# Hybrid attention step with product-key expert feed-forward, prompt and sample tokens

A Trainium2 kernel in raw Bass, and a series of changes to it. Each change is traced through the code, then its result is given.

The kernel runs one layer step over four prompt tiles of 128 tokens and one tile of eight sample tokens. `layout()` builds one plan of positions, and the gather, scalar, tensor and vector engines each walk it in order, doing their own share of the pieces. `sync` issues its loads and stores in a hand-written order outside the plan. Attention scores use banks 0 and 1 and their transposed probabilities banks 2 and 3, and most other PSUM pieces alternate between banks 4 and 5 by their `MISC` index, with `full` and `free` counts ordering writer and reader. Expert rows are gathered into rings `U` and `V`, whose reuse is ordered by `u_landed`, `u_used`, `v_landed` and `v_used`.

## The inputs

The reference program's inputs, by name, type and shape:

~~~text
x_prompt: float32 [1, 512, 1024]
x_sample: float32 [8, 1, 1024]
cache_a_k: float32 [1, 8, 2048, 8, 64]
cache_a_v: float32 [1, 8, 2048, 8, 64]
cache_b_k: float32 [1, 8, 128, 2, 64]
cache_b_v: float32 [1, 8, 128, 2, 64]
norm_mix: float32 [1, 1024]
w_in: float32 [1, 1024, 4352]
w_branch_a: float32 [1, 512, 1024]
w_branch_b: float32 [1, 512, 1024]
w_out: float32 [1, 1024, 1024]
sink_b: float32 [1, 8]
norm_ffn: float32 [1, 1024]
w_peer_q: float32 [1, 1024, 2048]
peer_sub_keys: float32 [1, 2, 128, 128]
peer_u: float32 [1, 16384, 1024]
peer_v: float32 [1, 16384, 1024]
norm_final: float32 [1024]
~~~

## The kernel

This version passes the check below. Parts that the changes do not touch are left out, as marked.

~~~python
import numpy as np
import concourse.bass as bass
from concourse import mybir
from contextlib import ExitStack
P = 128
D = 1024
KO = D // P
SEQ, DEC, PAST = 512, 8, 2048
TILES = SEQ // P
SAMPLE = TILES
ALL = TILES + 1
HD, HA, HB, KVB = 64, 8, 8, 2
NH = HA + HB
WA, WB, WK = HA * HD, HB * HD, KVB * HD
QA, KA, VA, QB, KB, VB = 0, WA, 2 * WA, 3 * WA, 3 * WA + WB, 3 * WA + WB + WK
ZW = 3 * WA + WB + 2 * WK
D_IN = ZW + 2 * D
SCALE = HD ** -0.5
NEG = -1e30
EPS = 1e-6
CHUNK = 512
NK, PH, TOPK = 128, 8, 16
SLOTS = PH * TOPK
RECTS = [(0, 1, 16), (1, 1, 8), (2, 2, 5), (4, 4, 3), (8, 8, 1)]
assert all(any(a0 <= a < a0 + na and b < nb for a0, na, nb in RECTS)
           for a in range(TOPK) for b in range(TOPK) if (a + 1) * (b + 1) <= TOPK)
RECTS_AT = [(a, na, nb, sum(m * n for _, m, n in RECTS[:i])) for i, (a, na, nb) in enumerate(RECTS)]
CAND = sum(m * n for _, m, n in RECTS)
LOW = -3e38
FAR = 96
QUAD = 4
GATES = 4 * ALL
SLOT0, LAG = 64, 4
UQ = (TILES * SLOTS + DEC) // QUAD
PROMPT_Q = TILES * SLOTS // QUAD
TILE_Q = SLOTS // QUAD
def head_at(t, h):
    return 34 + 3 * h if t == 0 else SLOT0 + 22 + 25 * (t - 1) + 3 * h
def layout():
    plan = [[] for _ in range(SLOT0 + UQ + LAG + 6)]
    def put(x, *piece):
        plan[x].append(piece)
    for q in range(UQ + LAG):
        put(SLOT0 + q, "quad", q)
    for i in range(TILES * NH):
        x = i if i < SLOT0 else SLOT0 + (i - SLOT0) // 2
        t, hd = divmod(i, NH)
        if hd == 0 and t == 0:
            put(x, "gate", 0)
            put(x, "gate", 1)
            put(x, "turned", 0)
            put(x, "gate", 2)
            put(x, "first", 0)
            put(x, "gate", 3)
        elif hd == 0:
            put(x, "turned", t)
            put(x, "post", t - 1)
            put(x, "first", t)
        put(x, "att", t, hd)
        if hd == NH - 1:
            put(x, "end", t)
        if i + 4 < GATES:
            put(x, "gate", i + 4)
        if i < DEC:
            put(x, "sample_qk", i)
        elif i == 8:
            put(x, "sample_soft")
        elif i == 9:
            put(x, "sample_norm")
        elif i == 10:
            put(x, "sample_turn")
        elif 11 <= i < 15:
            put(x, "sample_pv", 2 * (i - 11))
            put(x, "sample_pv", 2 * (i - 11) + 1)
        elif i == 15:
            put(x, "sample_own")
    put(SLOT0, "post", TILES - 1)
    for t, (a, b, c, d, e) in {0: (23, 25, 27, 29, 30), 1: (41, 42, 43, 43, 44), 2: (50, 51, 52, 52, 53),
                               SAMPLE: (54, 55, 56, 56, 57), 3: (65, 66, 67, 67, 68)}.items():
        put(a, "branches", t, 0)
        put(b, "branches", t, 1)
        put(c, "merged", t)
        put(d, "out", t, 0)
        put(e, "out", t, 1)
    for t in range(ALL):
        x = head_at(t, 0)
        put(x - 3, "square", t)
        put(x - 2, "norm", t)
        put(x - 1, "hidden", t)
        for h in range(PH):
            x = head_at(t, h)
            for lag, stage in ((0, "query"), (0, "query_out"), (1, "score"), (1, "score_out"), (2, "lists"), (3, "sums"), (4, "pick"),
                               (5, "weigh")):
                put(x + lag, stage, t, h)
    put(head_at(SAMPLE, PH - 1) + 6, "sample_turn_lists")
    for t in range(TILES):
        for i in range(3):
            put(SLOT0 + (t + 1) * TILE_Q + LAG + i, "finish", t, i)
    for i in range(3):
        put(SLOT0 + UQ + LAG + i, "finish", SAMPLE, i)
    return plan
PLAN = layout()
USES = {"gate": 1, "turned": 4, "post": 2, "sample_soft": 2, "sample_turn": 1, "branches": 2, "merged": 2, "out": 1,
        "hidden": 2, "query": 1, "score": 1, "sample_turn_lists": 2}
MISC = {}
for _pieces in PLAN:
    for _piece in _pieces:
        for _j in range(USES.get(_piece[0], 0)):
            MISC[_piece + (_j,)] = len(MISC)
MISC0 = 5
MIX_ORDER = {t: i for i, t in enumerate((0, 1, 2, SAMPLE, 3))}
EARLY = 24
def ring(slots, buffers):
    where, filled, before, last = [], [], [], {}
    for s in range(slots):
        b = buffers(s)
        where.append(b)
        before.append(last.get(b))
        filled.append(where.count(b))
        last[b] = s
    return where, filled, before
UR, VR = 4, 8
U_AT, U_FILL, U_OLD = ring(TILES * SLOTS + DEC, lambda s: (0, 1, 3)[s % 3] if s < EARLY else s % UR)
V_AT, V_FILL, V_OLD = ring(TILES * SLOTS + DEC, lambda s: s % VR)
def hybrid_step_kernel(nc, x_p, x_s, cak, cav, cbk, cbv, g_mix, w_in, w_a, w_b, w_o, sink, g_ffn, w_pq, subk,
                       pu, pv, g_fin, masks_d, rope_d, sbias_d, ident_d, iota_d,
                       y_p, y_s, akp, avp, bkp, bvp, aks, avs, bks, bvs):
    f32, u32 = mybir.dt.float32, mybir.dt.uint32
    ALU, ACT, AX = mybir.AluOpType, mybir.ActivationFunctionType, mybir.AxisListType
    q_scratch = nc.dram_tensor("q_scratch", (DEC, WA + WB), f32).ap()
    g_scratch = nc.dram_tensor("g_scratch", (DEC, 2 * D), f32).ap()
    hn_scratch = nc.dram_tensor("hn_scratch", (DEC, D), f32).ap()
    with ExitStack() as ctx:
        def sb(name, shape, dt=f32):
            return ctx.enter_context(nc.sbuf_tensor(name, shape, dt))
        KTW, KBTW = (WA // P) * SEQ, KVB * SEQ
        arena = sb("arena", [P, ALL * ZW + KTW + KBTW])
        GT = sb("GT", [P, ALL, 2 * D])
        WR = sb("WR", [P, 16 * D])
        XS = sb("XS", [P, KO * ALL * P])
        PP = sb("PP", [P, 2 * D])
        GF = sb("GF", [P, 2 * D])
        ident = sb("ident", [P, P])
        skT = sb("skT", [P, 2, NK])
        iota = sb("iota", [P, CAND])
# ... lines 146 to 158 left out
        WM = sb("WM", [P, DEC, DEC])
# ... lines 160 to 167 left out
        Z = arena[:, 0:ALL * ZW].rearrange("p (t n) -> p t n", t=ALL)
        KT = arena[:, ALL * ZW:ALL * ZW + KTW].rearrange("p (c n) -> p c n", c=WA // P)
        KBT = arena[:, ALL * ZW + KTW:ALL * ZW + KTW + KBTW].rearrange("p (g n) -> p g n", g=KVB)
        xT = XS[:, :].rearrange("p (k n) -> p k n", k=KO)
        w_ring = [WR[:, i * KO * CHUNK:(i + 1) * KO * CHUNK].rearrange("p (k n) -> p k n", k=KO) for i in range(2)]
        qT = arena[:, SAMPLE * ZW:SAMPLE * ZW + D].rearrange("p (k n) -> p k n", k=KO)
        O = arena[:, SAMPLE * ZW + D:SAMPLE * ZW + 2 * D]
        KD = arena[:, SAMPLE * ZW + 2 * D:SAMPLE * ZW + 2 * D + 4 * HD]
        oT = [Z[:, t, 0:D].rearrange("p (k n) -> p k n", k=KO) for t in range(TILES)]
        Pr = PP[:, 0:D].rearrange("p (a n) -> p a n", a=2)
        PrT = PP[:, D:2 * D].rearrange("p (a n) -> p a n", a=2)
        maskA = GF[:, 0:4 * P]
        maskB = GF[:, 4 * P:6 * P]
        rope = GF[:, 768:768 + ALL * 2 * HD].rearrange("p (t c d) -> p t c d", t=ALL, c=2)
        sbias = GF[0:DEC * HB, 1408:2048]
        KVW = 3 * WA + 2 * WK
        SA = WR[:, 8 * D:16 * D]
        kv = [SA[:, i * KVW:(i + 1) * KVW] for i in range(2)]
        s0 = 2 * KVW
        prod = SA[:, s0:s0 + 3 * WA]
        qbc = [SA[:, s0 + 3 * WA + i * D:s0 + 3 * WA + (i + 1) * D] for i in range(2)]
        s1 = s0 + 3 * WA + 2 * D
        sS = SA[:, s1:s1 + 5 * 64].rearrange("p (c n) -> p c n", c=5)
        sP = SA[0:64, s1 + 320:s1 + 320 + 640]
        sPT = SA[:, s0:s0 + 320].rearrange("p (c n) -> p c n", c=5)
        vals = kv + [SA[:, s0 + 320:s0 + 320 + KVW]]
        w_ab = WR[:, 0:8 * D].rearrange("p (k n) -> p k n", k=8)
        w_out = WR[:, 8 * D:16 * D].rearrange("p (k n) -> p k n", k=KO)
        mT = XS[:, 4 * D:5 * D].rearrange("p (k n) -> p k n", k=KO)
        gate_a = [GT[:, t, 0:D] for t in range(TILES)] + [Z[:, 1, 0:D]]
        gate_b = [GT[:, t, D:2 * D] for t in range(TILES)] + [Z[:, 2, 0:D]]
        hidden, resid = gate_a, gate_b
        w_q0 = GT[:, SAMPLE, :].rearrange("p (k n) -> p k n", k=KO)
        w_q = WR[:, :].rearrange("p (k n) -> p k n", k=KO)
        gfin, gffn = Z[:, 3, D:2 * D], GF[:, D:2 * D]
        hnT = XS[:, 0:D].rearrange("p (k n) -> p k n", k=KO)
        qpT = XS[:, D:D + 512].rearrange("p (b c n) -> p b c n", b=2, c=2)
        Ssc = XS[:, D + 512:2 * D].rearrange("p (b c n) -> p b c n", b=2, c=2)
        eF = GF[:, 768:768 + SLOTS]
        topv = GF[:, 896:960].rearrange("p (b c k) -> p b c k", b=2, c=2)
        topi = GF[:, 960:1024].bitcast(u32).rearrange("p (b c k) -> p b c k", b=2, c=2)
        U = [XS[:, (2 + j) * D:(3 + j) * D] for j in range(3)] + [Z[:, 0, 0:D]]
        V = [arena[:, ALL * ZW + j * D:ALL * ZW + (j + 1) * D] for j in range(3)] + [PP[:, 0:D], PP[:, D:2 * D]]
        V += [Z[:, t, D:2 * D] for t in range(3)]
        diag = [Z[:, j // 2, 2 * D + (j % 2) * P:2 * D + (j % 2 + 1) * P] for j in range(8)]
        hbc = [WR[:, j * D:(j + 1) * D] for j in range(DEC)]
        junk = O
        ss, std, rstd = stats[:, 0:5], stats[:, 5:10], stats[:, 10:15]
        nm, den, rden, es = stats[:, 16:32], stats[:, 32:48], stats[:, 48:64], stats[:, 64:72]
        hss, hstd, hrstd = stats[:, 72:73], stats[:, 73:74], stats[:, 74:75]
        yss, ysum, ystd, yrstd = stats[:, 76:78], stats[:, 78:79], stats[:, 79:80], stats[:, 80:81]
        gsum, grec = stats[:, 82:84], stats[:, 84:86]
        nm_s, den_s, rden_s, es_s = stats[:, 86:88], stats[:, 88:90], stats[:, 92:94], stats[0:64, 94:95]
        epsc = stats[:, 90:91]
        bank = [ctx.enter_context(nc.psum_tensor(f"bank{i}", [P, CHUNK], f32)) for i in range(8)]
        acc = [bank[6:8], bank[2:4]]
        S = {}
        def sem(name):
            S[name] = ctx.enter_context(nc.semaphore(name))
            return S[name]
        full = [sem(f"full{i}") for i in range(8)]
        free = [sem(f"free{i}") for i in range(8)]
        for n in ("x_in", "const_in", "w_in0", "w_in1", "wab_in", "wout_in", "wq_in", "wq0_in", "gffn_in", "gfin_in",
                  "x_zero", "copies", "stat", "std", "rstd", "xs", "rot", "rot_s", "probs", "pv", "onorm", "merged",
                  "x_again", "dve", "kvzero", "q_out", "kv_in0", "kv_in1", "q_in0", "q_in1", "v_in0", "v_in1", "v_in2",
                  "qk", "sP", "sE", "sW", "sO", "sT", "hn", "hstat", "hstd", "u_used", "v_used", "gelu", "w", "diag",
                  "ystat", "ysum", "ystd", "y_out", "gexp_in", "gexp", "chosen", "listed", "gated", "y_ready", "hn_out",
                  "id_in", "es_in", "es_out", "sg", "swm", "tT", "kd", "eps", "g_out", "ga_in", "gb_in"):
            sem(n)
        stored = [sem(f"stored{t}") for t in range(TILES)]
        u_landed = [sem(f"u_landed{j}") for j in range(UR)]
        v_landed = [sem(f"v_landed{j}") for j in range(VR)]
# ... lines 240 to 246 left out
        CHUNK_AT = [QA, KA, VA, QB] + [ZW + c * CHUNK for c in range(4)]
        XLOADS, CONSTS = 16 * ALL, 16 * 14
        Z_ORDER = (SAMPLE, 0, 1, 2, 3)
        def misc_bank(*item):
            return 4 + MISC[item] % 2
        def filled(eng, *item):
            eng.wait_ge(full[misc_bank(*item)], MISC0 + MISC[item] // 2 + 1)
            return bank[misc_bank(*item)]
        def emptied(eng, *item):
            eng.wait_ge(free[misc_bank(*item)], MISC0 + MISC[item] // 2 + 1)
        def nth(t, hd):
            return 5 + 8 * t + hd // 2
        @block.sync
        def _(sp):
# ... lines 261 to 267 left out
            sp.dma_start(w_ring[0], w_in_v[:, :, 0:CHUNK]).then_inc(S["w_in0"], 16)
            sp.dma_start(GF[:, 0:768], masks_d).then_inc(S["const_in"], 16)
            sp.dma_start(GF[:, 768:1408], rope_d).then_inc(S["const_in"], 16)
            sp.dma_start(sbias, sbias_d).then_inc(S["const_in"], 16)
            sp.dma_start(iota[:, :], iota_d.partition_broadcast(P)).then_inc(S["const_in"], 16)
# ... lines 273 to 277 left out
            def copy_a(times=1):
                for _ in range(times):
                    src, dst = copies.pop(0)
                    n = (PAST - 1) * WA // 64
                    sp.dma_start(dst[0:PAST - 1, :].rearrange("s n -> (s n)").rearrange("(a n) -> a n", n=n),
                                 src[1:PAST, :].rearrange("s n -> (s n)").rearrange("(a n) -> a n", n=n)).then_inc(S["copies"], 16)
            def chunk(c):
                sp.dma_start(w_ring[c % 2], w_in_v[:, :, CHUNK_AT[c]:CHUNK_AT[c] + CHUNK]).then_inc(S[f"w_in{c % 2}"], 16)
            def past(k, landed, ca, cb, b):
                sp.dma_start(k[:, 0:WA], ca[b, PAST - P:PAST, :]).then_inc(landed, 16)
                sp.dma_start(k[0:FAR, WA:2 * WA], ca[b, PAST - CHUNK:PAST - P:4, :]).then_inc(landed, 16)
                sp.dma_start(k[0:FAR, 2 * WA:3 * WA], ca[b, 0:PAST - CHUNK:16, :]).then_inc(landed, 16)
                sp.dma_start(k[:, 3 * WA:3 * WA + WK], cb[b, :, :]).then_inc(landed, 16)
            def present(k, landed, na, nb, b):
                sp.dma_start(k[FAR:FAR + 1, WA:2 * WA], na[b, PAST - 1:PAST, :]).then_inc(landed, 16)
                sp.dma_start(k[0:1, 3 * WA + WK:KVW], nb[b, P - 1:P, :]).then_inc(landed, 16)
# ... lines 294 to 323 left out
            for t in range(TILES):
                sp.wait_ge(S["rot"], t + 1)
                rows = slice(t * P, (t + 1) * P)
                sp.dma_start(akp[rows, :], Z[:, t, KA:KA + WA]).then_inc(stored[t], 16)
                sp.dma_start(avp[rows, :], Z[:, t, VA:VA + WA]).then_inc(stored[t], 16)
                if t == TILES - 1:
                    sp.dma_start(bkp, Z[:, t, KB:KB + WK]).then_inc(stored[t], 16)
                    sp.dma_start(bvp, Z[:, t, VB:VB + WK]).then_inc(stored[t], 16)
            for b in range(2, DEC):
                if b in (3, 7):
# ... lines 334 to 342 left out
            for b in range(DEC):
                if b >= 3:
                    sp.wait_ge(S["sO"], b - 2)
                past(vals[b % 3], S[f"v_in{b % 3}"], cav, cbv, b)
                present(vals[b % 3], S[f"v_in{b % 3}"], avs, bvs, b)
                if b == 2:
                    sp.wait_ge(S["sW"], 2)
                    sp.dma_start(gffn, g_ffn.partition_broadcast(P)).then_inc(S["gffn_in"], 16)
            emptied(sp, "gate", GATES - ALL, 0)
            sp.dma_start(g_scratch, GT[0:DEC, SAMPLE, :]).then_inc(S["g_out"], 16)
            filled(sp, "gate", GATES - 1, 0)
            sp.dma_start(w_ab[:, 0:4, :], w_a_v).then_inc(S["wab_in"], 16)
            sp.dma_start(w_ab[:, 4:8, :], w_b_v).then_inc(S["wab_in"], 16)
            sp.wait_ge(S["sO"], DEC)
            sp.dma_start(w_out, w_o_v).then_inc(S["wout_in"], 16)
            sp.wait_ge(S["g_out"], 16)
            def query_weights(h):
                if h:
                    filled(sp, "query", 0, h - 1, 0)
                sp.dma_start(w_q0, w_pq_v[:, :, 2 * h * P:(2 * h + 2) * P]).then_inc(S["wq0_in"], 16)
            def x_again(t):
                sp.wait_ge(S["merged"], 2 * MIX_ORDER[t] + 2)
                n = P if t < TILES else DEC
                sp.dma_start(gate_b[t][0:n, :], x_p[t * P:(t + 1) * P, :] if t < TILES else x_s).then_inc(S["x_again"], 16)
            query_weights(0)
            copy_a(2)
            x_again(0)
            copy_a(len(copies))
            query_weights(1)
            query_weights(2)
            query_weights(3)
            x_again(1)
            sp.dma_start(gate_a[SAMPLE][0:DEC, :], g_scratch[:, 0:D]).then_inc(S["ga_in"], 16)
            query_weights(4)
            query_weights(5)
            query_weights(6)
            x_again(2)
            sp.dma_start(gate_b[SAMPLE][0:DEC, :], g_scratch[:, D:2 * D]).then_inc(S["gb_in"], 16)
            query_weights(7)
            x_again(SAMPLE)
            sp.wait_ge(S["onorm"], 2 * TILES)
            sp.wait_ge(stored[3], 64)
            sp.dma_start(gfin, g_fin.partition_broadcast(P)).then_inc(S["gfin_in"], 16)
            x_again(3)
            filled(sp, "out", 3, 1, 0)
            for c in range(4):
                sp.dma_start(w_q[:, :, c * CHUNK:(c + 1) * CHUNK], w_pq_v[:, :, c * CHUNK:(c + 1) * CHUNK]).then_inc(S["wq_in"], 16)
            def answer(t):
                sp.wait_ge(S["y_ready"], t + 1)
                sp.dma_start(y_p[t * P:(t + 1) * P, :], resid[t]).then_inc(S["y_out"], 16)
            answer(0)
            answer(1)
            sp.wait_ge(S["hn"], ALL)
            sp.dma_start(hn_scratch, hidden[SAMPLE][0:DEC, :]).then_inc(S["hn_out"], 16)
            answer(2)
            sp.wait_ge(S["hn_out"], 16)
            filled(sp, "query", SAMPLE, PH - 1, 0)
            for b in range(DEC):
                sp.dma_start(hbc[b], hn_scratch[b, :].partition_broadcast(P)).then_inc(hb_in[b], 16)
            answer(3)
            sp.wait_ge(S["y_ready"], ALL)
            sp.dma_start(y_s, resid[SAMPLE][0:DEC, :]).then_inc(S["y_out"], 16)
            sp.wait_ge(S["y_out"], 16 * ALL)
            for t in range(TILES):
                sp.wait_ge(stored[t], 32 if t < TILES - 1 else 64)
            sp.wait_ge(S["copies"], 16 * 18)
        @block.gpsimd
        def _(pool):
            nc.gpsimd.memset(GT[:, SAMPLE, 0:D], 0.0).then_inc(S["x_zero"], 1)
            nc.gpsimd.memset(epsc, EPS).then_inc(S["eps"], 1)
            nc.gpsimd.memset(WM[:, :, :], 0.0).then_inc(S["eps"], 1)
            nc.gpsimd.memset(kv[0], 0.0).then_inc(S["kvzero"], 1)
            nc.gpsimd.memset(kv[1], 0.0).then_inc(S["kvzero"], 1)
            def gather(dst, table, idx, landed):
                nc.gpsimd.indirect_dma_start(dst, None, table, bass.IndirectOffsetOnAxis(ap=idx, axis=0))\
                    .then_inc(landed, 16)
            def expert(s):
                if s >= TILES * SLOTS:
                    return idxT[:, s - TILES * SLOTS:s - TILES * SLOTS + 1]
                return e_all[:, s // SLOTS % 2, s % SLOTS:s % SLOTS + 1]
            def fetch_u(s):
                if s == TILES * SLOTS:
                    pool.wait_ge(S["tT"], 1)
                elif s < TILES * SLOTS and s % TOPK == 0:
                    pool.wait_ge(S["chosen"], s // TOPK + 1)
                if s == EARLY:
                    filled(pool, "out", 3, 1, 0)
                if U_OLD[s] is not None:
                    pool.wait_ge(S["u_used"], U_OLD[s] + 1)
                pool.nop(nofuse=True)
                gather(U[U_AT[s]], pu, expert(s), u_landed[U_AT[s]])
            def fetch_v(s):
                if s == 0:
                    pool.wait_ge(S["onorm"], 2 * TILES)
                    for t in range(3):
                        pool.wait_ge(stored[t], 32)
                if V_OLD[s] is not None:
                    pool.wait_ge(S["v_used"], V_OLD[s] + 1)
                pool.nop(nofuse=True)
                gather(V[V_AT[s]], pv, expert(s), v_landed[V_AT[s]])
            for pieces in PLAN:
                for piece in pieces:
                    if piece[0] == "quad":
                        q = piece[1]
                        for j in range(QUAD):
                            if q < UQ:
                                fetch_u(q * QUAD + j)
                            if q >= LAG:
                                fetch_v((q - LAG) * QUAD + j)
        @block.scalar
        def _(act):
# ... lines 454 to 468 left out
            def evac(dst, *item, blocks=4, cols=P):
                b = filled(act, *item)
                nc.scalar.activation(dst, b[:, 0:blocks * P].rearrange("p (k n) -> p k n", n=P)[:, :, 0:cols], ACT.Copy)\
                    .then_inc(free[misc_bank(*item)], 1)
            def exp_scores(t, hd):
                n = (t + 1) * P if hd < HA else min(t + 1, 2) * P
                act.wait_ge(free[hd % 2], nth(t, hd) + 1)
                nc.scalar.activation(Pr[:, hd % 2, 0:n], Pr[:, hd % 2, 0:n], ACT.Exp, bias=nm[:, hd:hd + 1], scale=-1.0,
                                     accum_out=den[:, hd:hd + 1]).then_inc(S["probs"], 1)
            def turn_out(t, hd):
                n = (t + 1) * P if hd < HA else min(t + 1, 2) * P
                act.wait_ge(full[2 + hd % 2], nth(t, hd) + 1)
                if hd >= 2 or t:
                    act.wait_ge(S["pv"], NH * t + hd - 1)
                nc.scalar.activation(PrT[:, hd % 2, 0:n], bank[2 + hd % 2][:, 0:n], ACT.Copy).then_inc(free[2 + hd % 2], 1)
            def quad(q):
# ... lines 485 to 490 left out
                elif q == UQ:
                    act.wait_ge(S["u_used"], TILES * SLOTS + DEC)
                    nc.scalar.activation(sdots[:, 1, :], sdots[:, 0, :], ACT.Gelu).then_inc(S["sg"], 1)
                v = q - LAG
                if 0 <= v < PROMPT_Q:
                    if v == 0:
                        act.wait_ge(S["onorm"], 2 * TILES)
                        act.wait_ge(stored[TILES - 1], 64)
                    act.wait_ge(S["w"], v + 1)
                    for j in range(QUAD):
# ... lines 501 to 505 left out
            for pieces in PLAN:
                for stage, *at in pieces:
# ... lines 508 to 530 left out
                    elif stage == "end":
                        act.wait_ge(S["es_in"], at[0] + 2)
                        nc.scalar.activation(es, es, ACT.Exp).then_inc(S["es_out"], 1)
                    elif stage == "post":
                        t = at[0]
                        act.wait_ge(stored[t], 32 if t < TILES - 1 else 64)
                        evac(oT[t][:, 0:4, :], "post", t, 0)
                        evac(oT[t][:, 4:8, :], "post", t, 1)
                    elif stage == "sample_soft":
                        act.wait_ge(S["sP"], 2)
# ... lines 541 to 561 left out
                    elif stage == "hidden":
                        evac(hnT[:, 0:4, :], "hidden", at[0], 0)
                        evac(hnT[:, 4:8, :], "hidden", at[0], 1)
                    elif stage == "query_out":
                        t, h = at
                        evac(qpT[:, h % 2, :, :], "query", t, h, 0, blocks=2)
                    elif stage == "score_out":
                        t, h = at
                        n = PH * t + h
                        if n >= 2:
                            act.wait_ge(S["listed"], n - 1)
                        evac(Ssc[:, h % 2, :, :], "score", t, h, 0, blocks=2)
                    elif stage == "pick":
                        n, h = PH * at[0] + at[1], at[1]
                        act.wait_ge(S["gexp_in"], n + 1)
                        nc.scalar.activation(gexp[:, h % 2, :], gexp[:, h % 2, :], ACT.Exp, accum_out=gsum[:, h % 2:h % 2 + 1])\
# ... lines 578 to 591 left out
        def _(pe):
            pe.wait_ge(S["id_in"], 32)
            def transpose_x(m):
                pe.wait_ge(S["xs"], m + 1)
                for half in range(2):
                    if m:
                        pe.wait_ge(free[half], m)
                    for k in range(4):
                        col = D + (4 * half + k) * P
                        last = nc.tensor.transpose(bank[half][:, k * P:(k + 1) * P], GT[:, m, col:col + P], ident[:, :])
                    last.then_inc(full[half], 1)
# ... lines 603 to 621 left out
            def take(*item):
                i = MISC[item]
                pe.wait_ge(free[4 + i % 2], MISC0 + i // 2)
                return bank[4 + i % 2], full[4 + i % 2]
            def transposes(src, blocks, *item):
                b, landed = take(*item)
                for k in range(blocks):
                    last = nc.tensor.transpose(b[:, k * P:(k + 1) * P], src[:, k * P:(k + 1) * P], ident[:, :])
                last.then_inc(landed, 1)
            def span(t, hd):
                return (0, t + 1) if hd < HA else (max(t - 1, 0), t + 1)
            def score(t, hd):
                lo, hi = span(t, hd)
                h = hd % 8
                r = slice(HD * (h % 2), HD * (h % 2) + HD)
                pe.wait_ge(free[hd % 2], nth(t, hd))
                keys = KT[r, h // 2, lo * P:hi * P] if hd < HA else KBT[r, h // 4, lo * P:hi * P]
                nc.tensor.matmul(bank[hd % 2][:, 0:(hi - lo) * P], qT[r, (hd // 8) * 4 + h // 2, :], keys,
                                 start=True, stop=True).then_inc(full[hd % 2], 1)
            def turn(t, hd):
                lo, hi = span(t, hd)
                pe.wait_ge(S["probs"], t * NH + hd + 1)
                pe.wait_ge(free[2 + hd % 2], nth(t, hd))
                for k in range(hi - lo):
                    last = nc.tensor.transpose(bank[2 + hd % 2][:, k * P:(k + 1) * P], Pr[:, hd % 2, k * P:(k + 1) * P], ident[:, :])
                last.then_inc(full[2 + hd % 2], 1)
# ... lines 648 to 675 left out
            def quad(q):
                v = q - LAG
                if not 0 <= v < UQ:
                    return
                t = v // TILE_Q
                b, n = acc[t % 2], (P if t < TILES else DEC)
# ... lines 682 to 707 left out
            for pieces in PLAN:
                for stage, *at in pieces:
# ... lines 710 to 727 left out
                    elif stage == "first":
                        t = at[0]
                        pe.wait_ge(S["const_in"], CONSTS)
                        for j in range(4):
                            emptied(pe, "turned", t, j)
                        score(t, 0)
                        score(t, 1)
                    elif stage == "att":
                        t, hd = at
# ... lines 737 to 739 left out
                        if hd + 2 < NH:
                            score(t, hd + 2)
                    elif stage == "end":
                        values(at[0], NH - 1)
                    elif stage == "post":
                        t = at[0]
                        pe.wait_ge(S["onorm"], 2 * t + 2)
                        transposes(O[:, 0:CHUNK], 4, "post", t, 0)
                        transposes(O[:, CHUNK:D], 4, "post", t, 1)
                    elif stage == "sample_soft":
                        pe.wait_ge(S["qk"], DEC)
# ... lines 751 to 768 left out
                    elif stage == "branches":
# ... lines 770 to 774 left out
                        else:
                            emptied(pe, "post", t, 0)
                            emptied(pe, "post", t, 1)
                        outs = oT[t] if t < TILES else oTs
                        for br in range(2):
# ... lines 780 to 805 left out
                    elif stage == "hidden":
# ... lines 807 to 809 left out
                        transposes(hidden[t][:, CHUNK:D], 4, "hidden", t, 1)
                    elif stage == "query":
                        t, h = at
                        if t == 0:
# ... lines 814 to 817 left out
                        emptied(pe, "hidden", t, 1)
                        b, landed = take("query", t, h, 0)
                        for c in range(2):
                            for k in range(KO):
# ... lines 822 to 824 left out
                        last.then_inc(landed, 1)
                    elif stage == "score":
                        t, h = at
                        emptied(pe, "query", t, h, 0)
                        b, landed = take("score", t, h, 0)
                        for c in range(2):
                            last = nc.tensor.matmul(b[:, c * P:(c + 1) * P], qpT[:, h % 2, c, :], skT[:, c, :], start=True, stop=True)
                        last.then_inc(landed, 1)
                    elif stage == "sample_turn_lists":
                        pe.wait_ge(S["gated"], ALL * PH)
                        for i, src in enumerate((eF, gate_all[:, SAMPLE % 2, :])):
                            b, landed = take("sample_turn_lists", i)
                            nc.tensor.transpose(b[:, 0:P], src, ident[:, :]).then_inc(landed, 1)
        @block.vector
        def _(dve):
            V_ = nc.vector
            marks = [0]
            def mark(ins):
                ins.then_inc(S["dve"], 1)
                marks[0] += 1
            def settle():
                dve.wait_ge(S["dve"], marks[0])
# ... lines 847 to 862 left out
            def rotate(t):
                dve.wait_ge(free[2 + t], 5)
                for src, heads in ((QA, 2 * HA), (QB, HB + KVB)):
# ... lines 866 to 868 left out
                    H = HD // 2
# ... lines 870 to 880 left out
            def scored(t, hd):
                lo, hi = (0, t + 1) if hd < HA else (max(t - 1, 0), t + 1)
                n = (hi - lo) * P
                mask = maskA[:, 4 * P - n:4 * P] if hd < HA else maskB[:, 2 * P - n:2 * P]
                dve.wait_ge(full[hd % 2], nth(t, hd) + 1)
                if hd >= 2 or t:
                    dve.wait_ge(full[2 + hd % 2], nth(t, hd))
                V_.tensor_tensor_reduce(out=Pr[:, hd % 2, 0:n], in0=bank[hd % 2][:, 0:n], in1=mask, scale=-SCALE,
                                        scalar=3e38 if hd < HA else nsink[:, hd - HA:hd - HA + 1],
                                        op0=ALU.add, op1=ALU.min, accum_out=nm[:, hd:hd + 1]).then_inc(free[hd % 2], 1)
            def normalise(t, br):
# ... lines 892 to 901 left out
                else:
                    dve.wait_ge(S["probs"], NH * t + 8)
                    if t:
                        filled(dve, "post", t - 1, 0)
                        filled(dve, "post", t - 1, 1)
                mark(V_.reciprocal(rden[:, hs], den[:, hs]))
                settle()
# ... lines 909 to 949 left out
            def sample_norm():
                dve.wait_ge(S["sE"], 2)
                dve.wait_ge(S["es_out"], 1)
                mark(V_.tensor_tensor(den_s[0:64, 1:2], den_s[0:64, 1:2], es_s, ALU.add))
                settle()
                mark(V_.reciprocal(rden_s[0:64, :], den_s[0:64, :]))
                settle()
                V_.tensor_scalar(sP[:, 0:384], sP[:, 0:384], rden_s[0:64, 0:1], None, ALU.mult).then_inc(S["sW"], 1)
                V_.tensor_scalar(sP[:, 384:640], sP[:, 384:640], rden_s[0:64, 1:2], None, ALU.mult).then_inc(S["sW"], 1)
            def sample_own():
                dve.wait_ge(S["sO"], DEC)
                for r in range(2):
                    rows = slice(HD * r, HD * r + HD)
                    src = bank[6][rows, 0:4 * 66].rearrange("p (c x) -> p c x", x=66)[:, :, r:r + 57:8]
                    mark(V_.tensor_copy(oTs[rows, 0:4, :], src))
                    for g in range(KVB):
                        src = bank[6][g * HD:(g + 1) * HD, 256:320].rearrange("p (b h) -> p h b", h=HB)[:, 4 * g + r:4 * g + r + 3:2, :]
                        mark(V_.tensor_copy(oTs[rows, 4 + 2 * g:6 + 2 * g, :], src))
                settle()
                dve.sem_inc(S["sT"], 1)
                dve.sem_inc(free[6], 1)
            def best16(lists):
                dve.nop(nofuse=True)
                for src, val, pos in lists:
                    mark(V_.max(val[:, 0:8], src))
                settle()
                dve.nop(nofuse=True)
                for src, val, pos in lists:
                    mark(V_.max_index(pos[:, 0:8], val[:, 0:8], src))
                settle()
                dve.nop(nofuse=True)
                for src, val, pos in lists:
                    mark(V_.match_replace(src, val[:, 0:8], src, LOW))
                settle()
                dve.nop(nofuse=True)
                for src, val, pos in lists:
                    mark(V_.max(val[:, 8:16], src))
                settle()
                dve.nop(nofuse=True)
                for src, val, pos in lists:
                    mark(V_.max_index(pos[:, 8:16], val[:, 8:16], src))
                settle()
                dve.nop(nofuse=True)
            def lists(t, h):
                emptied(dve, "score", t, h, 0)
                settle()
                best16([(Ssc[:, h % 2, c, :], topv[:, h % 2, c, :], topi[:, h % 2, c, :]) for c in range(2)])
                V_.tensor_copy(topif[:, h % 2, :, :], topi[:, h % 2, :, :]).then_inc(S["listed"], 1)
            def sums(t, h):
                n = PH * t + h
                dve.wait_ge(S["listed"], n + 1)
                dve.nop(nofuse=True)
# ... lines 1002 to 1016 left out
                V_.tensor_tensor(gexp[:, h % 2, :], best[:, h % 2, :], best[:, h % 2, 0:1].to_broadcast([P, TOPK]), ALU.subtract)\
                    .then_inc(S["gexp_in"], 1)
            def pick(t, h):
                settle()
                mark(V_.tensor_copy(bposf[:, :], bpos[:, h % 2, :]))
# ... lines 1022 to 1029 left out
                if t < TILES:
                    if t >= 2:
                        dve.wait_ge(S["v_used"], SLOTS * (t - 2) + TOPK * (h + 1))
                    V_.tensor_copy(e_all[:, t % 2, h * TOPK:(h + 1) * TOPK], eF[:, h * TOPK:(h + 1) * TOPK]).then_inc(S["chosen"], 1)
            def weigh(t, h):
                n = PH * t + h
                dve.wait_ge(S["gexp"], n + 1)
                mark(V_.reciprocal(grec[:, h % 2:h % 2 + 1], gsum[:, h % 2:h % 2 + 1]))
                settle()
                V_.tensor_scalar(gate_all[:, t % 2, h * TOPK:(h + 1) * TOPK], gexp[:, h % 2, :], grec[:, h % 2:h % 2 + 1], None,
                                 ALU.mult).then_inc(S["gated"], 1)
# ... lines 1041 to 1071 left out
            for pieces in PLAN:
                for stage, *at in pieces:
# ... lines 1074 to 1101 left out
                    elif stage == "branches":
                        t, c = at
                        n = P if t < TILES else DEC
                        ga, gb = (g[t][0:n, c * CHUNK:(c + 1) * CHUNK] for g in (gate_a, gate_b))
                        if t == SAMPLE:
                            dve.wait_ge(S["ga_in"], 16)
                            dve.wait_ge(S["gb_in"], 16)
                        for br, g in enumerate((ga, gb)):
                            b = filled(dve, "branches", t, c, br)
                            V_.tensor_tensor(g, g, b[0:n, :], ALU.mult).then_inc(free[misc_bank("branches", t, c, br)], 1)
# ... lines 1112 to 1114 left out
                    elif stage == "out":
                        t, c = at
                        n = P if t < TILES else DEC
                        dve.wait_ge(S["x_again"], 16 * (MIX_ORDER[t] + 1))
                        b = filled(dve, "out", t, c, 0)
                        r = resid[t][0:n, c * CHUNK:(c + 1) * CHUNK]
                        V_.tensor_tensor(r, r, b[0:n, :], ALU.add).then_inc(free[misc_bank("out", t, c, 0)], 1)
                    elif stage == "norm":
# ... lines 1123 to 1127 left out
                        settle()
                        V_.scalar_tensor_tensor(hidden[t], resid[t], hrstd, gffn, ALU.mult, ALU.mult).then_inc(S["hn"], 1)
                    elif stage == "lists":
                        lists(*at)
                    elif stage == "sums":
                        sums(*at)
                    elif stage == "pick":
                        pick(*at)
                    elif stage == "weigh":
                        weigh(*at)
                    elif stage == "sample_turn_lists":
                        for i, dst in enumerate((idxT, gateT)):
                            b = filled(dve, "sample_turn_lists", i)
# ... lines 1141 to 1158 left out
_INS = ['x_prompt', 'x_sample', 'cache_a_k', 'cache_a_v', 'cache_b_k', 'cache_b_v', 'norm_mix', 'w_in', 'w_branch_a',
        'w_branch_b', 'w_out', 'sink_b', 'norm_ffn', 'w_peer_q', 'peer_sub_keys', 'peer_u', 'peer_v', 'norm_final']
_OUTS = [(1, SEQ, D), (DEC, 1, D), (1, 1, SEQ, HA, HD), (1, 1, SEQ, HA, HD), (1, 1, P, KVB, HD), (1, 1, P, KVB, HD),
         (1, DEC, PAST, HA, HD), (1, DEC, PAST, HA, HD), (1, DEC, P, KVB, HD), (1, DEC, P, KVB, HD)]
def _tables():
    t, s = np.arange(P)[:, None], np.arange(P)[None, :]
    def count_a(off, near):
        n = (near & (off <= 128)).astype(int) + (off % 4 == 0) + (off % 16 == 0)
        return np.where(off >= 0, n, 0)
    def bias(n):
        return np.where(n > 0, np.log(np.maximum(n, 1)) / SCALE, NEG)
# ... lines 1170 to 1188 left out
    sb = np.tile(sb.astype(np.float32), (DEC * HB, 1))
    return {"masks": masks, "rope": rope.reshape(P, -1), "sbias": sb, "ident": np.eye(P, dtype=np.float32),
            "iota": np.arange(CAND, dtype=np.float32)}
def kernel(**inputs):
# ... lines 1193 to 1198 left out
    for name, a in named:
        arrays[f"in_{name}_dram"] = a
        args.append(nc.dram_tensor(f"in_{name}_dram", a.shape, _mybir.dt.from_np(a.dtype), kind="ExternalInput").ap())
    for i, shape in enumerate(_OUTS):
        args.append(nc.dram_tensor(f"out_{i}_dram", shape, _mybir.dt.float32, kind="ExternalOutput").ap())
# ... lines 1204 to 1213 left out
~~~

## The check

Each version is built for the chip and then run in the instruction-level simulator with its race detector on. The run must end, and the outputs must be finite and agree with the reference within bounds. A version can fail by a data race (a PSUM bank conflict among them), a semaphore race, a deadlock, NaN or inf, wrong values, a read of memory that it has not written, or a refusal by the build. The simulator fills memory that was never written with NaN and refuses most reads of bytes that still belong to an earlier tile.

## Change 1, to the kernel above

~~~diff
--- before.py
+++ after.py
@@ -30,7 +30,7 @@
 FAR = 96
 QUAD = 4
 GATES = 4 * ALL
-SLOT0, LAG = 64, 4
+SLOT0, LAG = 41, 12
 UQ = (TILES * SLOTS + DEC) // QUAD
 PROMPT_Q = TILES * SLOTS // QUAD
 TILE_Q = SLOTS // QUAD
@@ -74,9 +74,9 @@
             put(x, "sample_pv", 2 * (i - 11) + 1)
         elif i == 15:
             put(x, "sample_own")
-    put(SLOT0, "post", TILES - 1)
-    for t, (a, b, c, d, e) in {0: (23, 25, 27, 29, 30), 1: (41, 42, 43, 43, 44), 2: (50, 51, 52, 52, 53),
-                               SAMPLE: (54, 55, 56, 56, 57), 3: (65, 66, 67, 67, 68)}.items():
+    put(SLOT0 + 12, "post", TILES - 1)
+    for t, (a, b, c, d, e) in {0: (23, 25, 27, 29, 30), 1: (41, 42, 43, 43, 44), 2: (45, 46, 47, 47, 48),
+                               SAMPLE: (49, 50, 51, 51, 52), 3: (54, 55, 56, 56, 57)}.items():
         put(a, "branches", t, 0)
         put(b, "branches", t, 1)
         put(c, "merged", t)
@@ -109,7 +109,7 @@
             MISC[_piece + (_j,)] = len(MISC)
 MISC0 = 5
 MIX_ORDER = {t: i for i, t in enumerate((0, 1, 2, SAMPLE, 3))}
-EARLY = 24
+EARLY = 72
 def ring(slots, buffers):
     where, filled, before, last = [], [], [], {}
     for s in range(slots):
~~~

The change starts the expert slots at position 41 with a lag of 12, moves the last `post` and the later mix stages earlier, and raises `EARLY` to 72. Two things are to be checked: whether each `x_again` load is issued without `sync` first waiting on a query that the plan places after that tile's `out`, and whether `U[2]` is gathered only once `mT` is finished with.

`sync` issues `x_again(2)` behind `query_weights(6)`, which waits through `filled(sp, "query", 0, h - 1, 0)` for tile 0's head 5. The plan puts that query at 34 + 15 = 49 and tile 2's first `out` at 47. There the vector engine waits for `x_again` to reach 48, with 32 issued.

Held at 47, it runs no further `scored`. `score(3, 9)`, issued in head 7's `att` at 48, goes unread, so `exp_scores(3, 9)` parks on `free[1]`, short of nth + 1 = 34. The tensor engine needs the same 34 for `score(3, 11)`, in head 9's `att` at 49, which precedes the query. Vector waits for `sync`, `sync` for the query, and the query for the vector engine. `x_again(SAMPLE)` has the same fault (query at 52, `out` at 51), but stands later.

`U[2]` and `mT` are both `XS[:, 4 * D:5 * D]`. Its first slot is 74, behind slot 72's wait on `out` of tile 3; that wait sits at 59, after `out` at 57. This place holds, but the kernel deadlocks at the first.

Verdict: it deadlocks.

Result: the version deadlocked.

~~~text
DeadlockException: Deadlock detected!
simulate(): machine quiescent with 39 timeline(s) still parked — deadlock:
  Core 0: ACT waits for DVE, DVE waits for SP, SP waits for PE, PE waits for ACT.
  Core 0: ACT is stuck at I-6062 (Activation, kernel.py:476): free1 (Sem109) is
~~~

## Change 2, to the kernel above

~~~diff
--- before.py
+++ after.py
@@ -109,7 +109,7 @@
             MISC[_piece + (_j,)] = len(MISC)
 MISC0 = 5
 MIX_ORDER = {t: i for i, t in enumerate((0, 1, 2, SAMPLE, 3))}
-EARLY = 24
+EARLY = 72
 def ring(slots, buffers):
     where, filled, before, last = [], [], [], {}
     for s in range(slots):
~~~

The change raises `EARLY` from 24 to 72, so the first 72 U gathers rotate over three buffers instead of the first 24. Two things are to be checked: whether `U_FILL` and `U_OLD` still give the right `u_landed` and `u_used` counts across the switch to four buffers, and whether the first gather into `U[2]` still follows the last read of `mT`.

`ring` appends the buffer before it counts, so a slot's fill includes itself, and `last` carries across the switch. Slots 0 to 71 give buffers 0, 1 and 3 twenty-four fills each. Slot 72 takes buffer 72 % 4 = 0 as fill 25, with `U_OLD` 69, so its gather waits for `u_used` 70. Slots 73 and 75 follow slots 70 and 71 on buffers 1 and 3. Slot 74 is buffer 2's first fill, with `U_OLD` `None`. Both counts therefore name the right predecessor.

`U[2]` and `mT` are the same bytes, `XS[:, 4 * D:5 * D]`. No slot below 72 takes buffer 2, and slot 74 is issued after slot 72, where `s == EARLY` runs `filled(pool, "out", 3, 1, 0)`. Tile 3 is last in `MIX_ORDER`, and the Trainium skill ("TensorE: Matmul & The Clock Gate") states that matmuls complete in program order, so that count covers every read of `mT`.

Slot 72 lies in quad 18, position 82, while that `out` lies at 68, so nothing it needs is behind the wait.

Verdict: it passes the check.

Result: the version passed the check.

## Change 3, on top of change 2

~~~diff
--- before.py
+++ after.py
@@ -30,7 +30,7 @@
 FAR = 96
 QUAD = 4
 GATES = 4 * ALL
-SLOT0, LAG = 64, 4
+SLOT0, LAG = 41, 12
 UQ = (TILES * SLOTS + DEC) // QUAD
 PROMPT_Q = TILES * SLOTS // QUAD
 TILE_Q = SLOTS // QUAD
@@ -74,9 +74,9 @@
             put(x, "sample_pv", 2 * (i - 11) + 1)
         elif i == 15:
             put(x, "sample_own")
-    put(SLOT0, "post", TILES - 1)
-    for t, (a, b, c, d, e) in {0: (23, 25, 27, 29, 30), 1: (41, 42, 43, 43, 44), 2: (50, 51, 52, 52, 53),
-                               SAMPLE: (54, 55, 56, 56, 57), 3: (65, 66, 67, 67, 68)}.items():
+    put(SLOT0 + 12, "post", TILES - 1)
+    for t, (a, b, c, d, e) in {0: (23, 25, 27, 29, 30), 1: (41, 42, 43, 43, 44), 2: (45, 46, 47, 47, 48),
+                               SAMPLE: (49, 50, 51, 51, 52), 3: (54, 55, 56, 56, 57)}.items():
         put(a, "branches", t, 0)
         put(b, "branches", t, 1)
         put(c, "merged", t)
@@ -374,14 +374,13 @@
             x_again(1)
             sp.dma_start(gate_a[SAMPLE][0:DEC, :], g_scratch[:, 0:D]).then_inc(S["ga_in"], 16)
             query_weights(4)
+            x_again(2)
+            sp.dma_start(gate_b[SAMPLE][0:DEC, :], g_scratch[:, D:2 * D]).then_inc(S["gb_in"], 16)
             query_weights(5)
             query_weights(6)
-            x_again(2)
-            sp.dma_start(gate_b[SAMPLE][0:DEC, :], g_scratch[:, D:2 * D]).then_inc(S["gb_in"], 16)
+            x_again(SAMPLE)
             query_weights(7)
-            x_again(SAMPLE)
             sp.wait_ge(S["onorm"], 2 * TILES)
-            sp.wait_ge(stored[3], 64)
             sp.dma_start(gfin, g_fin.partition_broadcast(P)).then_inc(S["gfin_in"], 16)
             x_again(3)
             filled(sp, "out", 3, 1, 0)
~~~

The change starts the expert slots earlier with a longer lag, moves the mix stages, reorders the `sync` loads, and drops the `stored[3]` wait before the `gfin` load. Two things are to be checked: whether the stores from `Z[:, 3, :]` have finished reading before `gfin` overwrites it, and whether every `x_again` load can be issued before the vector engine blocks on it in `out`.

`gfin` covers columns 1024 to 2047 of `Z[:, 3, :]`; of the tile's stores only `avp`, columns 1024 to 1535, reads there. `x_again(0)`, a 128-row load, follows that 128-row store on the same queue, and both use 16 engines. The Trainium skill ("DMA: Bandwidth & Descriptors") states that an engine's semaphore increment lands only after every earlier write from that engine. The vector engine waits for all 16 in tile 0's `out` at 29, and tile 0's queries depend on that `out`. `sync` waits for head 6's query before `gfin`, so the store has landed and its reading is over.

`x_again(1)` needs head 2's query at 40 and `branches` at 42, against `out` at 43. `x_again(2)` needs 43 and 46, against 47. `x_again(SAMPLE)` needs 49 and 50, against 51. `x_again(3)` needs head 6's query at 52, `onorm` 8, which `post` at 53 also needs, and `branches` at 55, against 56. The `gb_in` load follows `x_again(2)`, before the sample's `branches` at 49. Every load waits only on earlier positions.

Verdict: it passes the check.

Result: the version passed the check.

## Change 4, to the kernel above

~~~diff
--- before.py
+++ after.py
@@ -30,12 +30,15 @@
 FAR = 96
 QUAD = 4
 GATES = 4 * ALL
-SLOT0, LAG = 64, 4
+SLOT0, LAG = 31, 20
+G = 2
+R = P // G
+NHEADS = TILES * PH
 UQ = (TILES * SLOTS + DEC) // QUAD
 PROMPT_Q = TILES * SLOTS // QUAD
 TILE_Q = SLOTS // QUAD
 def head_at(t, h):
-    return 34 + 3 * h if t == 0 else SLOT0 + 22 + 25 * (t - 1) + 3 * h
+    return 26 + 3 * h if t == 0 else SLOT0 + 26 + 24 * (t - 1) + 3 * h
 def layout():
     plan = [[] for _ in range(SLOT0 + UQ + LAG + 6)]
     def put(x, *piece):
@@ -74,9 +77,9 @@
             put(x, "sample_pv", 2 * (i - 11) + 1)
         elif i == 15:
             put(x, "sample_own")
-    put(SLOT0, "post", TILES - 1)
-    for t, (a, b, c, d, e) in {0: (23, 25, 27, 29, 30), 1: (41, 42, 43, 43, 44), 2: (50, 51, 52, 52, 53),
-                               SAMPLE: (54, 55, 56, 56, 57), 3: (65, 66, 67, 67, 68)}.items():
+    put(SLOT0 + 17, "post", TILES - 1)
+    for t, (a, b, c, d, e) in {0: (19, 20, 21, 21, 22), 1: (33, 34, 35, 35, 36), 2: (40, 41, 42, 42, 43),
+                               SAMPLE: (44, 45, 46, 46, 47), 3: (48, 49, 50, 50, 51)}.items():
         put(a, "branches", t, 0)
         put(b, "branches", t, 1)
         put(c, "merged", t)
~~~

The change starts the expert slots at position 31 with a lag of 20, moves the head and mix stages to earlier positions, and defines three constants. Two things are to be checked: whether the gather at slot `EARLY` can get past its wait on `out` of tile 3 before any engine that `out` depends on needs that gather, and whether each `x_again` load is issued before its `out` blocks.

Slot 24 is `s == EARLY`, so before gathering it the gather engine waits in `filled(pool, "out", 3, 1, 0)`. Slot 24 opens quad 6, at position 31 + 6 = 37, and that `out` is at 51. Slots 0 to 23 fill `U[0]` eight times; slot 24 is its ninth fill. The vector engine's quad 6 needs it, `u_landed[0]` at 9 × 16 = 144, and the quad precedes the `att` pieces at 37.

Attention is unfinished there: 37 carries heads 11 and 12 of tile 2, and tile 3 runs from 39 to 47. `score(2, 13)`, issued in head 11's `att`, gets no `scored`, so `exp_scores(2, 13)` parks on `free[1]`, short of nth + 1 = 28, and `turn(2, 13)` parks on `probs`. The tensor engine never reaches 51. Gather waits for tensor, tensor for scalar, scalar for vector, vector for gather.

The `x_again` loads wait on earlier positions: 34 before `out` at 35, 41 before 42, 45 before 46, 49 before 50. That place holds, and the new constants feed nothing printed; the gather deadlocks the kernel.

Verdict: it deadlocks.

Result: the version deadlocked.

~~~text
DeadlockException: Deadlock detected!
simulate(): machine quiescent with 11 timeline(s) still parked — deadlock:
  Core 0: PL waits for PE, PE waits for ACT, ACT waits for DVE, DVE waits for PL.
  Core 0: PL is stuck at I-448 (EventSemaphore, just before kernel.py:420): full4 (Sem104) is 38 and must be >= 58. PE I-9331 (Matmult, kernel.py:632) would add 1, but comes 40 instructions after I-9280, where PE is stuck; 56 more instructions would add to it.
  Core 0: PE is stuck at I-9280 (EventSemaphore, just before kernel.py:649): probs (Sem134) is 45 and must be >= 46. ACT I-5974 (Activation, kernel.py:479) would add 1, but ACT is stuck at it; 18 more instructions would add to it.
[cut]
~~~
